# A change to a kernel

A Trainium2 kernel in raw Bass. Each change is traced through the code before it is run; then its result is given, and at the end why.

## The inputs

From the reference program:

~~~python
D_MODEL = 1024
BATCH = 1
SEQ = 512
DEPTH = 1
CTX_LEN = 256
GRID_W = 64
RET_HEADS = 8
RET_DK = 64
RET_DV = 64
QK_WIDTH = RET_HEADS * RET_DK
RET_WIDTH = RET_HEADS * RET_DV
RET_CHUNK = 128
ROPE_PAIRS_PER_AXIS = RET_DK // 4
ROPE_BASE = 10000.0
FNET_GROUPS = 4
FNET_GROUP_DIM = 128
FNET_WIDTH = FNET_GROUPS * FNET_GROUP_DIM
MIX_WIDTH = RET_WIDTH + FNET_WIDTH
Q_OFF = 0
K_OFF = Q_OFF + QK_WIDTH
V_OFF = K_OFF + QK_WIDTH
G_OFF = V_OFF + RET_WIDTH
F_OFF = G_OFF + RET_WIDTH
IN_WIDTH = F_OFF + FNET_WIDTH
PEER_HEADS = 8
PEER_D_KEY = 256
PEER_N_KEYS = 128
PEER_N_EXPERTS = PEER_N_KEYS * PEER_N_KEYS
PEER_TOPK = 16
PEER_BLOCK = 128
N_MOD = 6
EPS = 1e-6
kernel_name = 'hybrid_retention_fnet_peer_dit_layer'
_drawn_inputs = setup_inputs
def setup_inputs(seed: int = 0) -> dict:
    key = jax.random.key(seed)
    ks = jax.random.split(key, 24)
    f32 = jnp.float32
    def nrm(k, shape, scale):
        return jax.random.normal(k, shape, f32) * scale
    def gain(k, shape):
        return 1.0 + 0.05 * jax.random.normal(k, shape, f32)
    base_decay = -(5.0 + jnp.arange(RET_HEADS, dtype=f32)) * np.float32(np.log(2.0))
    return {
        'x': nrm(ks[0], (BATCH, SEQ, D_MODEL), 1.0),
        'c': nrm(ks[1], (BATCH, D_MODEL), 1.0),
        'ctx': nrm(ks[2], (BATCH, CTX_LEN, D_MODEL), 1.0),
        'c_ctx': nrm(ks[3], (D_MODEL,), 1.0),
        'w_ada': nrm(ks[4], (DEPTH, D_MODEL, N_MOD * D_MODEL), 0.5 * D_MODEL ** -0.5),
        'b_ada': nrm(ks[5], (DEPTH, N_MOD * D_MODEL), 0.01),
        'norm_pre_mix': gain(ks[6], (DEPTH, D_MODEL)),
        'norm_post_mix': gain(ks[7], (DEPTH, D_MODEL)),
        'w_in': nrm(ks[8], (DEPTH, D_MODEL, IN_WIDTH), D_MODEL ** -0.5),
        'ret_decay_fwd': base_decay[None, :] + nrm(ks[9], (DEPTH, RET_HEADS), 0.05),
        'ret_decay_bwd': base_decay[None, :] + nrm(ks[10], (DEPTH, RET_HEADS), 0.05),
        'ret_norm_gain': gain(ks[11], (DEPTH, RET_WIDTH)),
        'w_out': nrm(ks[12], (DEPTH, MIX_WIDTH, D_MODEL), MIX_WIDTH ** -0.5),
        'norm_pre_ffn': gain(ks[13], (DEPTH, D_MODEL)),
        'norm_post_ffn': gain(ks[14], (DEPTH, D_MODEL)),
        'peer_w_query': nrm(ks[15], (DEPTH, D_MODEL, PEER_HEADS * PEER_D_KEY), D_MODEL ** -0.5),
        'peer_sub_keys_1': nrm(ks[16], (DEPTH, PEER_N_KEYS, PEER_D_KEY // 2), (PEER_D_KEY // 2) ** -0.5),
        'peer_sub_keys_2': nrm(ks[17], (DEPTH, PEER_N_KEYS, PEER_D_KEY // 2), (PEER_D_KEY // 2) ** -0.5),
        'peer_u': nrm(ks[18], (DEPTH, PEER_N_EXPERTS, D_MODEL), D_MODEL ** -0.5),
        'peer_v': nrm(ks[19], (DEPTH, PEER_N_EXPERTS, D_MODEL), D_MODEL ** -0.5),
    }
def setup_inputs(seed=0):
    import zlib
    import numpy as np
    out = dict(_drawn_inputs(seed))
    spreads = {}
    factors = {'norm_post_ffn': 3.984}
    for name, (base, spread) in spreads.items():
        noise = np.random.default_rng([zlib.crc32(name.encode()), seed]).standard_normal(out[name].shape)
        drawn = base * np.exp(spread * noise) if base else spread * noise
        out[name] = jnp.asarray(drawn.astype(out[name].dtype))
    for name, factor in factors.items():
        out[name] = (out[name] * factor).astype(out[name].dtype)
    return out
~~~

## The kernel

This version passes the check below. Parts that the changes do not touch are left out, as marked.

~~~python
from contextlib import ExitStack
import math
import numpy as np
import concourse.bass as bass
from concourse import mybir
F32 = mybir.dt.float32
F32R = mybir.dt.float32r
U32 = mybir.dt.uint32
F16 = mybir.dt.float16
ALU = mybir.AluOpType
ACT = mybir.ActivationFunctionType
AX = mybir.AxisListType.X
P = 128
D = 1024
KC = D // P
N = 512
TB = N // P
NCTX = 256
CB = NCTX // P
GRID_W = 64
# ... lines 21 to 26 left out
PH = 8
TOPK = 16
CAND = 64
PICKS = PH * TOPK
KEYS = 128
EB = 128
# ... lines 33 to 36 left out
OUT_UNITS = ((0, 2), (0, 3), (1, 2), (1, 3), (0, 0), (0, 1), (1, 0), (1, 1))
Q_BANKS = (0, 1)
ND = 384
TD = ND // P
TOP_ORDER = (3, 0, 1, 2)
# ... lines 42 to 49 stand in the diff
CHUNK_STEPS = CHUNK // TOK_STEP
CHUNKS = ND // CHUNK
GRP = 8
GROUPS_V = EB // GRP
BUFS = 2
# ... lines 55 to 89 stand in the diff
def plan_units():
    units = []
    for piece in (1, 2, 4, 0, 3):
        units += [("in", piece * W512, j) for j in range(4)]
    units += [("out", half * W512, j) for half, j in OUT_UNITS]
    units += [("q", c * P, 0) for c in range(2 * PH)]
    return units
def build(nc, x, ctxt, cols, w_ada, w_in, w_out, w_q, keys, u_t, u_nat, v_nat, rope, dft, dft_small, ident_in,
# ... lines 98 to 101 left out
    with es:
        def sem(name):
            return es.enter_context(nc.semaphore(name))
        base = 16896
        K = 1024
        rA = base
        rC = rA + 32 * K
        rH = rC + 16 * K
        rD = rH + 8 * K
        rE = rD + 16 * K
        rJ = rE + 32 * K
# ... lines 113 to 118 left out
        def at(name, offset, shape, dt=F32):
            return nc.alloc_sbuf_tensor_at(name, [P] + shape, dt, offset=offset)
# ... lines 121 to 128 left out
        dft_hi = at("dft_hi", rA, [2 * TB, N], F32R)
# ... lines 130 to 136 left out
        dft_raw = at("dft_raw", rC, [2 * TB, N])
# ... lines 138 to 141 left out
        part_acc = [at(f"part_acc{g}", (rH if g < 2 else rF) + 4 * K * (g % 2), [D]) for g in range(4)]
        diag = at("diag", rG + 8 * K, [2, D])
        xT = at("xT", rA + 16 * K, [KC, N])
        cxT = at("cxT", rB + 8 * K, [KC, NCTX])
        gate = at("gate", rH, [TB, W512])
        gg_both = at("gg_both", rB + 8 * K, [2, D])
        gg_last = at("gg_last", rH + 4 * K, [D])
# ... lines 149 to 156 stand in the diff
        y_lo = at("y_lo", rE + 8 * K, [2, 2, N], F32R)
        scores = at("scores", rE, [HEADS, N])
        picks = at("picks", rE + 16 * K, [3, TB, PICKS])
        onehot = at("onehot", rE + 16 * K, [2, 3, TOK_STEP, P], F16)
        one_plain = at("one_plain", rE + 28 * K, [2, TOK_STEP, P], F16)
        rope_tmp = at("rope_tmp", rJ, [2, 2, W512])
        cx = at("cx", rJ + 8 * K, [CB, D])
        four_hi = at("four_hi", rJ, [GROUPS, N], F32R)
        four_lo = at("four_lo", rJ + 8 * K, [GROUPS, N], F32R)
        q_t = at("q_t", rJ, [2, N])
        w_f32 = at("w_f32", rJ + 4 * K, [ND])
        picks_h = at("picks_h", rJ + 6 * K, [4, ND, 2], F16)
# ... lines 169 to 176 stand in the diff
        cv_sb = at("cv_sb", rG + 8 * K, [CB, W512])
        ck_sb = at("ck_sb", rG + 12 * K, [CB, W512])
# ... lines 179 to 199 left out
        grp_g = at("grp_g", rF, [BUFS, GRP, ND])
        grp_w = at("grp_w", rF + 24 * K, [BUFS, CHUNKS, GRP, CHUNK])
# ... lines 202 to 208 left out
        ones = small("ones", [P])
# ... lines 210 to 238 left out
        sp_w = small("sp_w", [PICKS])
        sp_act = small("sp_act", [PICKS])
        sp_coef = small("sp_coef", [PICKS])
# ... lines 242 to 245 left out
        ps = es.enter_context(nc.psum_tensor("ps", [P, 8, 512], F32))
        y_banks = ps[:].rearrange("p (t h) n -> p t (h n)", h=2)
        wide = y_banks[:, TB - 1, :]
        eq = ps[:, 2:6, :].rearrange("p b n -> p (b n)").rearrange("p (h k a) -> p h k a", h=PH, k=TOPK)
        cols_in, ident_ld, x_in, cx_in = sem("cols_in"), sem("ident_ld"), sem("x_in"), sem("cx_in")
        rope_in, tail_in, dft_in, x_again = sem("rope_in"), sem("tail_in"), sem("dft_in"), sem("x_again")
# ... lines 252 to 254 left out
        ada_used, split_hi, split_lo, split_used = (
            sem("ada_used"), sem("split_hi"), sem("split_lo"), sem("split_used"))
        iotas, silu_done, lg_step = sem("iotas"), sem("silu_done"), sem("lg_step")
        ada_done, rows_out, modc_done, part_done = sem("ada_done"), sem("rows_out"), sem("modc_done"), sem("part_done")
        mod2_sum, mod2_step, diag_done, gg_sum = sem("mod2_sum"), sem("mod2_step"), sem("diag_done"), sem("gg_sum")
# ... lines 260 to 265 left out
        proj_taken, f_rest, rope_step = sem("proj_taken"), sem("f_rest"), sem("rope_step")
        dft_r, dft_l = sem("dft_r"), sem("dft_l")
# ... lines 268 to 286 left out
        ptr_done, ptr_taken = sem("ptr_done"), sem("ptr_taken")
        blk_in = [sem(f"blk_in{i}") for i in range(U_RING)]
        u_hi, act_done, gelu_done = sem("u_hi"), sem("act_done"), sem("gelu_done")
# ... lines 290 to 296 stand in the diff
        cur_done, oh_done, w_mm, w_evac = sem("cur_done"), sem("oh_done"), sem("w_mm"), sem("w_evac")
        w_stored = [sem("w_stored0"), sem("w_stored1")]
        v_hi, v_lo, coef_done, coef_r, coef_l, v_mm = (
            sem("v_hi"), sem("v_lo"), sem("coef_done"), sem("coef_r"), sem("coef_l"), sem("v_mm"))
        grp_in = [sem(f"grp_in{i}") for i in range(BUFS)]
# ... lines 302 to 322 left out
        n_proj = 5
# ... lines 324 to 326 left out
        parts = 4 * KC
# ... lines 328 to 334 left out
        def _(sp):
# ... lines 336 to 349 left out
            for kc in range(KC):
                sp.dma_start(ada_w[kc][:], w_ada[kc * P:(kc + 1) * P, 0:2 * D]).then_inc(ada_in[kc], 16)
            for n in range(n_units):
                if n == 8:
                    sp.dma_start(dft_raw[:], dft).then_inc(dft_in, 16)
# ... lines 355 to 363 left out
            def load_u(b):
                if b >= U_RING:
                    sp.wait_ge(u_lo, b - U_RING + 1)
                sp.dma_start(blk_raw[b % U_RING][:], u_t[b:b + 1, :, :].rearrange("a p n -> p (a n)"),
                             ).then_inc(blk_in[b % U_RING], 16)
            def store_w(chunk, piece):
                e = EB // CHUNK_STEPS
                dst = w_dram[chunk:chunk + 1, :, :].rearrange("a p n -> p (a n)")
                sp.dma_start(dst[:, piece * (e * CHUNK):(piece + 1) * (e * CHUNK)],
                             w_stage[:, chunk % 2, piece * e:(piece + 1) * e, :].rearrange("p b t -> p (b t)"),
                             ).then_inc(w_stored[chunk % 2], 16)
            def load_v(b):
                if b >= U_RING:
                    sp.wait_ge(v_lo, b - U_RING + 1)
                else:
                    sp.wait_ge(u_lo, EB - U_RING + b + 1)
                sp.dma_start(blk_raw[b % U_RING][:], v_nat[b * P:(b + 1) * P, :]).then_inc(blk_in[b % U_RING], 16)
# ... lines 381 to 388 left out
            for b in range(EB):
                if b + U_RING < EB:
                    load_u(b + U_RING)
# ... lines 392 to 398 stand in the diff
                        store_w(stored // CHUNK_STEPS, stored % CHUNK_STEPS)
                        stored += 1
            assert stored == CHUNKS * CHUNK_STEPS
            for half in range(2):
                sp.wait_ge(w_stored[half], 16 * CHUNK_STEPS * (CHUNKS // 2))
# ... lines 404 to 412 left out
        def _(pool):
            pool.iota(iota_b[:], [[1, P]], base=0, channel_multiplier=0,
                      allow_small_or_imprecise_dtypes=True).then_inc(iotas, 1)
            pool.iota(iota_k[:], [[1, TOPK]], base=0, channel_multiplier=0,
                      allow_small_or_imprecise_dtypes=True).then_inc(iotas, 1)
            pool.iota(ck_pos[:, 0, :], [[-P, CB]], base=NCTX - 1, channel_multiplier=-1,
                      allow_small_or_imprecise_dtypes=True).then_inc(iotas, 1)
            pool.iota(ck_pos[:, 1, :], [[P, CB]], base=0, channel_multiplier=1,
                      allow_small_or_imprecise_dtypes=True).then_inc(iotas, 1)
            pool.iota(delta[:], [[1, P]], base=0, channel_multiplier=-1,
                      allow_small_or_imprecise_dtypes=True).then_inc(iotas, 1)
            pool.iota(pos_rows[:, 0, :], [[1, P]], base=1, channel_multiplier=0,
                      allow_small_or_imprecise_dtypes=True).then_inc(iotas, 1)
            pool.iota(pos_rows[:, 1, :], [[-1, P]], base=P, channel_multiplier=0,
                      allow_small_or_imprecise_dtypes=True).then_inc(iotas, 1)
            pool.memset(ones[:], 1.0).then_inc(iotas, 1)
            pool.memset(blocks[:], 0.0).then_inc(iotas, 1)
            pool.wait_ge(iotas, 9)
            for a in range(2):
                pool.memset(blocks[64 * a:64 * a + 64, 64 * a:64 * a + 64], 1.0).then_inc(iotas, 1)
            pool.wait_ge(iotas, 11)
            pool.memset(row_start[:, 0:1], 0.0).then_inc(iotas, 1)
            for i0, i1, at0, width in ((1, 4, 16, 8), (4, 8, 40, 4), (8, 16, 56, 1)):
                pool.iota(row_start[:, i0:i1], [[width, i1 - i0]], base=at0, channel_multiplier=0,
                          allow_small_or_imprecise_dtypes=True).then_inc(iotas, 1)
            pool.iota(low_bits[:], [[0, 1]], base=15, channel_multiplier=0).then_inc(iotas, 1)
            pool.wait_ge(split_used, 16)
            pool.memset(state[0][:, 0, :, :], 0.0).then_inc(iotas, 1)
            pool.memset(state[1][:, 0, :, :], 0.0).then_inc(iotas, 1)
            def rest(b):
                pool.wait_ge(u_hi, b + 1)
# ... lines 444 to 454 stand in the diff
                rest(b)
                for k in due:
# ... lines 457 to 463 left out
            for i in (0, 2):
# ... lines 465 to 467 left out
                pool.tensor_tensor(fin[:, tb, :], fin[:, tb, :], x2_back[:, tb, :], ALU.add).then_inc(fin_done[1], 1)
        @block.scalar
        def _(act):
# ... lines 471 to 480 left out
            def squares(srcs, to, first):
                for m, (src, bank) in enumerate(srcs):
                    if first + m:
                        act.wait_ge(sq_done, first + m)
# ... lines 485 to 498 left out
            def round_full(src, dst, m):
                act.wait_ge(full_done, m + 1)
                act.activation(dst, src, ACT.Copy).then_inc(full_hi, 1)
            for kc in range(KC):
                act.wait_ge(tr_done, 2 * kc + 1)
                act.activation(xT[:, kc, :], ps[:, 4 + 2 * kc % 4, :], ACT.Copy).then_inc(xt_taken, 1)
            act.wait_ge(ada_done, 1)
            act.activation(mod_rows[0:2, 0:D], ps[0:2, 0:2, :].rearrange("p a n -> p (a n)"),
                           ACT.Copy).then_inc(rows_out, 1)
            def round_unit(n):
# ... lines 509 to 518 left out
                act.activation(ws_hi[slot(s)][:], raw[:, n % RAW, :], ACT.Copy).then_inc(split_hi, 1)
            def take_piece(p):
                act.wait_ge(split_used, 4 * p + 4)
                for tb in range(TB):
                    src = ps[:, x_banks[p][tb], :]
                    dst, f = [(k_sb[:, tb, :], ACT.Copy), (v_sb[:, tb, :], ACT.Copy), (f_hi[:, tb, :], ACT.Copy),
                              (q_sb[:, tb, :], ACT.Copy), (gate[:, tb, :], ACT.Silu)][p]
                    act.activation(dst, src, f).then_inc(proj_taken, 1)
                for cb in range(CB if p < 2 else 0):
# ... lines 528 to 537 stand in the diff
                            round_full(xT[:, kc, :], hT_hi[:, kc, :], 2 * kc)
                            round_full(cxT[:, kc, :], cT_hi[:, kc, :], 2 * kc + 1)
                if 0 < p < n_proj - 1:
                    take_piece(p - 1)
# ... lines 542 to 559 stand in the diff
            def round_y(g):
                for t in range(2):
# ... lines 562 to 564 left out
                    act.activation(y_hi[:, g % 2, t, :], ps[:, 2 * g + t, :], ACT.Copy).then_inc(y_r, 1)
            def round_four(g):
                act.wait_ge(dft2_done, g + 1)
                act.activation(four_hi[:, g, :], ps[:, 2 * g, :], ACT.Copy).then_inc(four_r, 1)
# ... lines 569 to 582 left out
            act.wait_ge(iotas, 7)
# ... lines 584 to 646 left out
            def take_q(m):
# ... lines 648 to 650 left out
                act.activation(q_t[:, m % 2, :], ps[:, Q_BANKS[m % 2], :], ACT.Copy).then_inc(q_taken, 1)
# ... lines 652 to 656 left out
            def round_u(b, used, used_value):
                act.wait_ge(blk_in[b % U_RING], 16 * (b // U_RING + 1))
                act.wait_ge(used, used_value)
                act.activation(ws_hi[b % 2][:], blk_raw[b % U_RING][:], ACT.Copy).then_inc(u_hi, 1)
            def gelu(b):
                act.wait_ge(act_done, b + 1)
                if b >= 2:
                    act.wait_ge(g_out[b % 2], 16 * (b // 2))
# ... lines 665 to 670 stand in the diff
                              g_dram[:, g * GRP * ND:(g + 1) * GRP * ND]).then_inc(grp_in[buf], 16)
                act.dma_start(grp_w[:, buf, :, :, :].rearrange("p a b t -> p a (b t)"),
                              w_dram[:, :, g * GRP * CHUNK:(g + 1) * GRP * CHUNK].rearrange("a p n -> p a n"),
                              ).then_inc(grp_in[buf], 16)
            def take_w(q):
                chunk, k = divmod(q, CHUNK_STEPS)
                if k == 0 and chunk >= 2:
                    act.wait_ge(w_stored[chunk % 2], 16 * CHUNK_STEPS * (chunk // 2))
                act.wait_ge(w_mm, q + 1)
                for r in range(2):
                    t0 = TOK_STEP * k + 4 * r
# ... lines 682 to 687 stand in the diff
            take_q(2 * PH - 1)
            for b in range(EB):
                if b + 2 < EB:
                    round_u(b + 2, act_done, b + 1)
                gelu(b)
                if b == EXP_AT:
                    act.wait_ge(top_step, search_steps)
# ... lines 695 to 721 stand in the diff
                            act.wait_ge(g_out[half], 16 * (EB // 2))
                    load_group(b // GRP + BUFS - 1)
# ... lines 724 to 726 left out
            act.wait_ge(v_lo, EB)
            for i, tb in enumerate(FIN_ORDER):
                if tb < TD:
                    act.wait_ge(v_whole, tb + 1)
                else:
                    act.wait_ge(rows_used, 2 * PICKS)
# ... lines 733 to 738 left out
        def _(dve):
            dve.wait_ge(silu_done, 1)
            steps = [0]
            def lgs(ins):
                steps[0] += 1
                ins.then_inc(lg_step, 1)
# ... lines 745 to 756 left out
            dve.wait_ge(iotas, 7)
# ... lines 758 to 871 left out
            def scan(d):
# ... lines 873 to 875 left out
                for n in range(TB):
# ... lines 877 to 883 left out
                    for a in range(2):
                        own = blocks_of(ps[:, n, :], a)
                        if n:
                            ins = dve.tensor_tensor(blocks_of(new, a), blocks_of(new, a), own, ALU.add)
                        else:
                            ins = dve.tensor_copy(blocks_of(new, a), own)
# ... lines 890 to 1048 left out
            for m in range(KC + 1):
                if m < KC:
# ... lines 1051 to 1054 left out
                    dve.tensor_scalar(full2[:, m % 2, :], ps[:, 2 + m % 4, :], mod2_a[:, m:m + 1], mod2[:, 1, m:m + 1],
                                      ALU.mult, ALU.add).then_inc(full_done, 1)
# ... lines 1057 to 1065 left out
            def step(ins, wait=True):
                n[0] += 1
                ins.then_inc(top_step, 1)
# ... lines 1069 to 1095 left out
                    rest_unit(28 + m)
                    take_pair(m - 3)
# ... lines 1098 to 1105 stand in the diff
                    best_keys((tb,), (k,), [(h, a) for h in range(PH) for a in range(2)], between)
                first, second = tv[k][:, 0, :, :], tv[k][:, 1, :, :]
                for i0, i1, at0, width in ((0, 1, 0, 16), (1, 4, 16, 8), (4, 8, 40, 4), (8, 16, 56, 1)):
                    shape = [P, PH, i1 - i0, width]
                    dst = cand[:, :, at0:at0 + (i1 - i0) * width].rearrange("p h (i j) -> p h i j", j=width)
                    step(dve.tensor_tensor(dst, first[:, :, i0:i1].unsqueeze(3).broadcast_to(shape),
                                           second[:, :, 0:width].unsqueeze(2).broadcast_to(shape), ALU.add), i0 == 8)
                top16([cand[:, h, :] for h in range(PH)], [first[:, h, :] for h in range(PH)],
                      [cp[:, h * TOPK:(h + 1) * TOPK] for h in range(PH)], PH, between)
                step(dve.tensor_scalar(cp_at[:, 0, :], cp[:], 56, 2, ALU.is_ge, ALU.mult))
                step(dve.scalar_tensor_tensor(cp_at[:, 1, :], cp[:], 40, cp_at[:, 0, :], ALU.is_ge, ALU.add))
                step(dve.scalar_tensor_tensor(cp_at[:, 2, :], cp[:], 16, cp_at[:, 1, :], ALU.is_ge, ALU.add))
                step(dve.tensor_tensor(cp_at[:, 3, :], low_bits[:].broadcast_to([P, PICKS]), cp_at[:, 2, :],
                                       ALU.logical_shift_right))
                step(dve.tensor_tensor(cp_at[:, 4, :], cp[:], cp_at[:, 3, :], ALU.bitwise_and))
                step(dve.tensor_copy(cpf[:, 0, :], cp[:]), False)
                step(dve.tensor_copy(cpf[:, 1, :], cp_at[:, 4, :]), False)
                step(dve.tensor_copy(tif[:, 1, :, :], ti[k][:, 1, :, :]), False)
                step(dve.tensor_copy(tif[:, 0, :, 0:1], ti[k][:, 0, :, 0:1]), False)
                step(dve.tensor_tensor(tif[:, 0, :, 1:TOPK], ti[k][:, 0, :, 1:TOPK], ti[k][:, 0, :, 0:TOPK - 1],
                                       ALU.subtract), False)
                step(dve.tensor_copy(sm[:, 0:PH], first[:, :, 0]))
                for half in range(2):
                    step(dve.tensor_tensor(eq.rearrange("p h k a -> p (h k) a"),
                                           cpf[:, half, :].unsqueeze(2).broadcast_to([P, PICKS, TOPK]),
                                           (iota_k if half else row_start)[:].unsqueeze(1).broadcast_to([P, PICKS, TOPK]),
                                           ALU.is_equal if half else ALU.is_ge))
                    step(dve.tensor_tensor(eq, eq, tif[:, half, :, :].unsqueeze(2).broadcast_to([P, PH, TOPK, TOPK]),
                                           ALU.mult))
                    step(dve.tensor_reduce(picks[:, half, tb, :], eq.rearrange("p h k a -> p (h k) a"), AX, ALU.add))
                    between()
                step(dve.tensor_tensor(picks[:, 2, tb, :].rearrange("p (h k) -> p h k", h=PH), first,
                                       sm[:, 0:PH].unsqueeze(2).broadcast_to([P, PH, TOPK]), ALU.subtract))
            rows_done = [0]
            def some_rows(count):
# ... lines 1141 to 1153 stand in the diff
                              ALU.add).then_inc(soft_step, 1)
            dve.wait_ge(soft_step, 1)
# ... lines 1156 to 1160 left out
            dve.tensor_copy(sp_w[:], picks[:, 2, TD, :]).then_inc(sp_w_done, 1)
            def twice(row):
                return row.unsqueeze(2).broadcast_to([P, ND, 2])
            for r in range(2):
                dve.wait_ge(ptr_done, r + 1)
                dve.tensor_copy(picks_h[:, r, :, :], twice(ps[:, 2 + r, 0:ND])).then_inc(ptr_taken, 1)
            dve.wait_ge(ptr_done, 3)
            dve.tensor_scalar(w_f32[:], ps[:, 4, 0:ND], W_SCALE, None, ALU.mult).then_inc(ptr_taken, 1)
            dve.wait_ge(ptr_taken, 3)
            dve.tensor_copy(picks_h[:, 2, :, :], twice(w_f32[:])).then_inc(ptr_taken, 1)
            dve.wait_ge(ptr_taken, 4)
            dve.tensor_tensor(picks_h[:, 3, :, :], twice(w_f32[:]), picks_h[:, 2, :, :], ALU.subtract).then_inc(ptr_taken, 1)
            dve.wait_ge(ptr_taken, 5)
# ... lines 1174 to 1177 left out
            def one_hots(q):
# ... lines 1179 to 1182 left out
                if q >= 2:
                    dve.wait_ge(w_mm, q - 1)
                    dve.wait_ge(oh_done, q - 1)
# ... lines 1186 to 1188 left out
                dve.tensor_tensor(pairs(onehot[:, p, 0, :, :]), pairs(one_plain[:, p, :, :]), over_keys(2), ALU.mult)
                dve.tensor_tensor(pairs(onehot[:, p, 1, :, :]), pairs(one_plain[:, p, :, :]), over_keys(3),
# ... lines 1191 to 1203 stand in the diff
                for _ in range(count):
                    mix_row(mixed[0])
                    mixed[0] += 1
# ... lines 1207 to 1210 left out
            for b in range(PART_A, EB):
                if b == REST_DVE:
                    dve.wait_ge(u_lo, REST_DVE)
                if b >= REST_DVE:
                    rest_u(b)
# ... lines 1216 to 1231 stand in the diff
                                  grp_g[:, buf, k, :].rearrange("p (a t) -> p a t", t=CHUNK),
                                  grp_w[:, buf, :, k, :], ALU.mult).then_inc(coef_done, 1)
            def rests(b):
                p = b % V_RING
                dve.wait_ge(v_hi, b + 1)
                dve.tensor_tensor(vs_lo[p][:], blk_raw[b % U_RING][:], vs_hi[p][:].bitcast(F32),
                                  ALU.subtract).then_inc(v_lo, 1)
                dve.wait_ge(coef_r, b + 1)
                dve.tensor_tensor(coef_lo[:, p, :], coef[:, b % 2, :], coef_hi[:, p, :].bitcast(F32),
                                  ALU.subtract).then_inc(coef_l, 1)
# ... lines 1242 to 1248 stand in the diff
                dve.wait_ge(ysq_done, TB + i + 1)
                dve.tensor_scalar(ss[:, tb:tb + 1], ss[:, tb:tb + 1], 1.0 / D, EPS, ALU.mult, ALU.add).then_inc(yms_done, 1)
# ... lines 1251 to 1255 left out
                if i % 2:
                    dve.wait_ge(y_scaled, TB + i + 1)
                    dve.tensor_tensor(fin[:, tb, :], fin[:, tb, :], x2_back[:, tb, :], ALU.add).then_inc(fin_done[0], 1)
        @block.tensor
        def _(pe):
# ... lines 1261 to 1304 left out
            def transpose_pair(m):
                if m >= 4:
                    pe.wait_ge(qk_taken, m - 3)
                for tb in range(TB):
# ... lines 1309 to 1324 stand in the diff
                if d:
                    pe.wait_ge(st_taken, 2 * TB)
                else:
                    pe.wait_ge(proj_taken, 20)
# ... lines 1329 to 1339 left out
            for p in range(n_proj):
                for j in range(4):
                    s = 4 * p + j
# ... lines 1343 to 1350 stand in the diff
                    rows_of = [(hT_hi, hT_lo, tb, x_banks[p][tb]) for tb in range(TB)]
                    rows_of += [(cT_hi, cT_lo, cb, c_banks[p][cb]) for cb in range(len(c_banks[p]))]
                    for r, (th, tl, tb, bank) in enumerate(rows_of):
                        if j == 0 and bank_free[p][r]:
                            pe.wait_ge(proj_taken, bank_free[p][r])
                        if p == 4 and j == 0 and r == 0:
                            pe.wait_ge(mod2_step, 1)
                        for kk in range(2):
                            kc = 2 * j + kk
                            if p == 4:
                                col = slice(tb * P, (tb + 1) * P)
                                last = split_mm(ps[:, bank, :], hi[:, kk, col], lo[:, kk, col], th[:, kc, :],
                                                tl[:, kc, :], kc == 0, kc == KC - 1)
# ... lines 1364 to 1369 stand in the diff
            for m in range(4):
                transpose_pair(m)
# ... lines 1372 to 1374 left out
            def dft1(g):
                for t in range(2):
# ... lines 1377 to 1381 left out
                    else:
                        pe.wait_ge(proj_taken, 24)
# ... lines 1384 to 1459 left out
            def out_part(s, tb, start, stop):
                half, j = OUT_UNITS[s - 20]
# ... lines 1462 to 1516 left out
            def query_part(m, kc):
# ... lines 1518 to 1522 left out
                if kc == KC - 1:
                    last.then_inc(split_used, 1)
# ... lines 1525 to 1537 left out
            def products(b, p, free):
                pe.wait_ge(u_lo, b + 1)
                if free is not None:
                    pe.wait_ge(gelu_done, free)
                hi = ws_hi[p][:].rearrange("p (c n) -> p c n", c=KC)
                lo = ws_lo[p][:].rearrange("p (c n) -> p c n", c=KC)
                for kc in range(KC):
                    last = split_mm(ps[:, p, 0:ND], hi[:, kc, :], lo[:, kc, :], hT_hi[:, kc, 0:ND], hT_lo[:, kc, 0:ND],
                                    kc == 0, kc == KC - 1)
                last.then_inc(act_done, 1)
            def spread(q, p, free):
                pe.wait_ge(oh_done, q + 1)
                if free is not None:
                    pe.wait_ge(w_evac, free)
                for t in range(TOK_STEP):
                    o = ps[:, 2 + t // 4, (t % 4) * P:(t % 4 + 1) * P]
                    for r in range(2):
                        last = pe.matmul(o, onehot[:, p, 2, t, :], onehot[:, p, r, t, :], start=r == 0, stop=r == 1)
# ... lines 1556 to 1572 stand in the diff
                return j // 8 * 7 + j % 8
            for j in range(16):
                part(j, PART_A + j, q0(j), 2 * q0(j) if q0(j) else None)
            with pe.Fori(1, STEPS // 14) as i:
                for j in range(16):
                    part(j, 16 * i + (PART_A + j), 14 * i + q0(j), 28 * i + 2 * q0(j))
            for j in range(STEPS // 14 * 16, PART_END - PART_A):
                part(j, PART_A + j, q0(j), 2 * q0(j))
            with pe.Fori(PART_END // 2, EB // 2) as i:
                for p in range(2):
# ... lines 1583 to 1589 stand in the diff
                        last = split_mm(ps[:, 2 * tb + half, :], coef_hi[:, p, tok], coef_lo[:, p, tok],
                                        vs_hi[p][:, col], vs_lo[p][:, col], first, final)
                    if final:
# ... lines 1593 to 1599 stand in the diff
                mix_experts(p, p, first=p == 0)
            with pe.Fori(1, EB // V_RING - 1) as i:
                for p in range(V_RING):
                    mix_experts(V_RING * i + p, p)
            for p in range(V_RING):
                mix_experts(EB - V_RING + p, p, final=p == V_RING - 1)
def tables():
    rows = N // GRID_W
# ... lines 1608 to 1623 left out
    return rope, np.ascontiguousarray(big.astype(f)), np.ascontiguousarray(small.astype(f)), np.eye(P, dtype=f)
# ... lines 1625 to 1643 left out
def kernel(**inputs):
# ... lines 1645 to 1650 left out
    g_dram = nc.dram_tensor("g_dram", [P, EB * ND + 1024], F32).ap()
    w_dram = nc.dram_tensor("w_dram", [CHUNKS, P, EB * CHUNK], F32).ap()
# ... lines 1653 to 1656 left out
~~~

## The check

Each version is built for the chip and then run in the instruction-level simulator with its race detector on. The run must end, and the outputs must be finite and agree with the reference within bounds. A version can fail by a data race, a semaphore race, a deadlock, NaN or inf, wrong values, a read of memory that it has not written, or a refusal by the build. The simulator fills memory that was never written with NaN and refuses most reads of bytes that still belong to an earlier tile.

## Change 1, to the kernel above

~~~diff
--- before.py
+++ after.py
@@ -42,8 +42,8 @@
 FIN_ORDER = (3, 0, 1, 2)
 TOK_STEP = 8
 STEPS = ND // TOK_STEP
-PART_A = 46
-EXP_AT = PART_A - 4
+PART_A = 54
+EXP_AT = PART_A - 3
 REST_DVE = PART_A + 2
 PART_END = PART_A + STEPS // 7 * 8 + STEPS % 7
 CHUNK = 64
@@ -55,35 +55,46 @@
 U_RING = 4
 V_RING = 4
 G_RING = 6
+G_EARLY = 9
 W_SCALE = 2.0 ** 14
 def spreads_after(b):
     if not PART_A <= b < PART_END or (b - PART_A) % 8 == 7:
         return None
     return (b - PART_A) // 8 * 7 + (b - PART_A) % 8
-EARLY_BLOCKS = 2
-SEARCH_ROWS = 12
+SEARCH_ROWS = ((0,) * 12, (0,) * 12, (1,) * 12, (1, 2) * 6)
 EARLY_ROWS = 6
-MIX_FROM = 122
+FIRST_ROWS = sum(map(sum, SEARCH_ROWS)) + EARLY_ROWS
+STORED_AT = PART_END + CHUNK_STEPS
+V_ACT = 11
+MIX_V = V_ACT + 3
 def share(count, i, n):
     return (i + 1) * count // n - i * count // n
 def act_rows(b):
-    if b < PART_A:
+    if b < PART_A or PART_END <= b < STORED_AT:
         return 0
     if b < PART_END:
         return 3 if spreads_after(b) is None else 1
-    late = PICKS - EARLY_BLOCKS * SEARCH_ROWS - EARLY_ROWS - STEPS - 3 * (PART_END - PART_A - STEPS)
-    return share(late, b - PART_END, MIX_FROM - PART_END) if b < MIX_FROM else 0
+    if b >= EB:
+        return 1 if b < EB + V_ACT else 0
+    late = PICKS - V_ACT - FIRST_ROWS - STEPS - 3 * (PART_END - PART_A - STEPS)
+    return share(late, b - STORED_AT, EB - STORED_AT)
 def mix_rows(b):
-    if b < MIX_FROM or b >= 2 * EB - 4:
-        return 0
-    if b < EB:
-        return 1
-    late = PICKS - (EB - MIX_FROM)
-    return share(late, b - EB, EB - 4)
+    return share(PICKS, b - MIX_V, EB - 4 - MIX_V) if MIX_V <= b < EB - 4 else 0
+def row_slot(k):
+    return k % (G_EARLY if k < FIRST_ROWS else G_RING)
+def row_turn(k):
+    return sum(row_slot(i) == row_slot(k) for i in range(k))
+def row_behind(k):
+    return max([i for i in range(k) if row_slot(i) == row_slot(k)], default=None)
 def gathers_at():
-    used = [14 + 9 * k // 8 for k in range(EARLY_BLOCKS * SEARCH_ROWS)] + [PART_A - 3] * EARLY_ROWS
-    used += [b for b in range(PART_A, EB) for _ in range(act_rows(b))]
-    first = [used[k - G_RING] + 2 if k >= G_RING else 10 + k for k in range(PICKS)]
+    third = sum(SEARCH_ROWS[2])
+    used = [19 + 5 * k // 4 for k in range(third)] + [34 + k for k in range(sum(SEARCH_ROWS[3]))]
+    used += [PART_A - 2] * EARLY_ROWS + [b for b in range(PART_A, EB + V_ACT) for _ in range(act_rows(b))]
+    first = []
+    for k in range(PICKS):
+        due = max(14 + k, used[k] - 5)
+        behind = row_behind(k)
+        first.append(due if behind is None else max(due, used[behind] + 2))
     return [[k for k in range(PICKS) if first[k] == b] for b in range(REST_DVE)]
 C_C, C_BADA, C_NPM, C_NPF, C_POST, C_RET, C_DECP, C_DECH, C_END = 0, 16, 64, 72, 80, 96, 100, 108, 124
 ROPE_KINDS = 6
@@ -149,8 +160,8 @@
         raw = at("raw", rD, [RAW, D])
         blk_raw = [at(f"blk_raw{i}", (rD, rD + 4 * K, rC, rC + 4 * K)[i], [D]) for i in range(U_RING)]
         g_buf = at("g_buf", rD + 8 * K, [2, ND])
-        row_at = (rH, rJ, rJ + 12 * K, rD + 12 * K, rC + 8 * K, rC + 12 * K)
-        rows = [at(f"rows{i}", row_at[i], [D]) for i in range(G_RING)]
+        row_at = (rH, rJ, rJ + 12 * K, rD + 12 * K, rC + 8 * K, rC + 12 * K, rJ + 8 * K, rE + 22 * K, rE + 26 * K)
+        rows = [at(f"rows{i}", row_at[i], [D]) for i in range(G_EARLY)]
         ws_hi = [at(f"ws_hi{i}", rE + 8 * K * i, [D], F32R) for i in range(SPLIT)]
         ws_lo = [at(f"ws_lo{i}", rE + 8 * K * i + 4 * K, [D], F32R) for i in range(SPLIT)]
         y_hi = at("y_hi", rE, [2, 2, N], F32R)
@@ -169,8 +180,8 @@
         coef = at("coef", rE + 16 * K, [2, ND])
         coef_hi = at("coef_hi", rE + 19 * K, [V_RING, ND], F32R)
         coef_lo = at("coef_lo", rE + 25 * K, [V_RING, ND], F32R)
-        vs_hi = [at(f"vs_hi{i}", (rE, rE + 8 * K, rA + 16 * K, rA + 24 * K)[i], [D], F32R) for i in range(V_RING)]
-        vs_lo = [at(f"vs_lo{i}", (rE, rE + 8 * K, rA + 16 * K, rA + 24 * K)[i] + 4 * K, [D], F32R) for i in range(V_RING)]
+        vs_hi = [at(f"vs_hi{i}", (rJ + 4 * K, rE, rE + 8 * K, rA + 16 * K)[i], [D], F32R) for i in range(V_RING)]
+        vs_lo = [at(f"vs_lo{i}", (rJ + 4 * K, rE, rE + 8 * K, rA + 16 * K)[i] + 4 * K, [D], F32R) for i in range(V_RING)]
         q_sb = at("q_sb", rF, [TB, W512])
         k_sb = at("k_sb", rF + 8 * K, [TB, W512])
         v_sb = at("v_sb", rG, [TB, W512])
@@ -290,7 +301,7 @@
         u_lo = sem("u_lo")
         x2_out, x2_in, h2_done, ids_done = (
             sem("x2_out"), sem("x2_in"), sem("h2_done"), sem("ids_done"))
-        rows_in = [sem(f"rows_in{i}") for i in range(G_RING)]
+        rows_in = [sem(f"rows_in{i}") for i in range(G_EARLY)]
         rows_used, sp_w_done, sp_gelu, sp_coef_done = (
             sem("rows_used"), sem("sp_w_done"), sem("sp_gelu"), sem("sp_coef_done"))
         g_out = [sem("g_out0"), sem("g_out1")]
@@ -392,7 +403,7 @@
                 else:
                     load_v(b + U_RING - EB)
                 q = spreads_after(b)
-                for _ in range(2 if b >= PART_END else q is not None and q >= CHUNK_STEPS):
+                for _ in range(b >= PART_END or q is not None and q >= CHUNK_STEPS):
                     if stored < CHUNKS * CHUNK_STEPS:
                         if stored % CHUNK_STEPS == 0:
                             sp.wait_ge(w_evac, 2 * CHUNK_STEPS * (stored // CHUNK_STEPS + 1))
@@ -444,11 +455,11 @@
                 pool.tensor_tensor(ws_lo[b % 2][:], blk_raw[b % U_RING][:], ws_hi[b % 2][:].bitcast(F32),
                                    ALU.subtract).then_inc(u_lo, 1)
             def gather(k):
-                if k >= G_RING:
-                    pool.wait_ge(rows_used, k - G_RING + 1)
-                pool.indirect_dma_start(rows[k % G_RING][:], None, u_nat if k < PICKS else v_nat,
+                if row_behind(k) is not None:
+                    pool.wait_ge(rows_used, row_behind(k) + 1)
+                pool.indirect_dma_start(rows[row_slot(k)][:], None, u_nat if k < PICKS else v_nat,
                                         bass.IndirectOffsetOnAxis(ids[:, k % PICKS:k % PICKS + 1], 0),
-                                        ).then_inc(rows_in[k % G_RING], 16)
+                                        ).then_inc(rows_in[row_slot(k)], 16)
             begun = False
             placed = gathers_at()
             for b, due in enumerate(placed):
@@ -528,10 +539,16 @@
                     src = ps[:, c_banks[p][cb], :]
                     act.activation([ck_sb, cv_sb][p][:, cb, :], src, ACT.Copy,
                                    scale=[DH ** -0.5, 1.0][p]).then_inc(proj_taken, 1)
+            def round_dft(m):
+                act.wait_ge(split_used, 4 * (n_proj - 1) + m + 1)
+                act.activation(dft_hi[:, 2 * m:2 * m + 2, :], dft_raw[:, 2 * m:2 * m + 2, :], ACT.Copy).then_inc(dft_r, 1)
             for p in range(n_proj):
                 for j in range(4):
                     if p == n_proj - 1 and j == 2:
                         take_piece(p - 1)
+                    if p == n_proj - 1 and j == 3:
+                        act.wait_ge(dft_in, 16)
+                        round_dft(0)
                     round_unit(4 * p + j)
                     if p == 0:
                         for kc in range(2 * j, 2 * j + 2):
@@ -542,18 +559,13 @@
             def take_pair(m):
                 act.wait_ge(qk_tr, m + 1)
                 act.activation((kT if m < 4 else qT)[:, m % 4, :], ps[:, m % 4, :], ACT.Copy).then_inc(qk_taken, 1)
-            def round_dft(m):
-                act.activation(dft_hi[:, 2 * m:2 * m + 2, :], dft_raw[:, 2 * m:2 * m + 2, :], ACT.Copy).then_inc(dft_r, 1)
-            act.wait_ge(dft_in, 16)
-            act.wait_ge(split_used, 4 * n_proj)
-            round_dft(0)
+            round_dft(1)
+            round_dft(2)
             for m in range(4):
                 take_pair(m)
-            round_dft(1)
+            round_dft(3)
             for m in range(4, 8):
                 take_pair(m)
-            round_dft(2)
-            round_dft(3)
             act.wait_ge(tail_in, 32)
             act.activation(dfs_hi[:], dfs_raw[:], ACT.Copy).then_inc(dft_r, 1)
             take_piece(n_proj - 1)
@@ -665,6 +677,14 @@
                 act.activation(g_buf[:, b % 2, :], ps[:, b % 2, 0:ND], ACT.Gelu).then_inc(gelu_done, 1)
                 act.wait_ge(gelu_done, b + 1)
                 act.dma_start(g_dram[:, b * ND:(b + 1) * ND], g_buf[:, b % 2, :]).then_inc(g_out[b % 2], 16)
+            def load_first_g(piece):
+                k = slice(piece * GRP // 2, (piece + 1) * GRP // 2)
+                act.dma_start(grp_g[:, 0, k, :].rearrange("p k n -> p (k n)"),
+                              g_dram[:, k.start * ND:k.stop * ND]).then_inc(grp_in[0], 16)
+            def load_first_w(piece):
+                a = slice(2 * piece, 2 * piece + 2)
+                act.dma_start(grp_w[:, 0, a, :, :].rearrange("p a b t -> p a (b t)"),
+                              w_dram[a, :, 0:GRP * CHUNK].rearrange("a p n -> p a n")).then_inc(grp_in[0], 16)
             def load_group(g):
                 buf = g % BUFS
                 act.dma_start(grp_g[:, buf, :, :].rearrange("p k n -> p (k n)"),
@@ -682,6 +702,19 @@
                     src = ps[:, 2 + r, :].rearrange("p (t b) -> p b t", t=4)
                     act.activation(w_stage[:, chunk % 2, :, t0:t0 + 4], src, ACT.Copy,
                                    scale=1.0 / W_SCALE).then_inc(w_evac, 1)
+            def round_v(b):
+                act.wait_ge(blk_in[b % U_RING], 16 * ((EB + b) // U_RING + 1))
+                if b == 0:
+                    act.wait_ge(oh_done, STEPS)
+                elif b == 1:
+                    act.wait_ge(act_done, EB - 1)
+                elif b < V_RING:
+                    act.wait_ge(act_done, EB)
+                else:
+                    act.wait_ge(v_mm, b - V_RING + 1)
+                act.activation(vs_hi[b % V_RING][:], blk_raw[b % U_RING][:], ACT.Copy).then_inc(v_hi, 1)
+                act.wait_ge(coef_done, b + 1)
+                act.activation(coef_hi[:, b % V_RING, :], coef[:, b % 2, :], ACT.Copy).then_inc(coef_r, 1)
             round_u(0, *unit_used(n_units - 4))
             take_q(2 * PH - 2)
             round_u(1, *unit_used(n_units - 3))
@@ -695,27 +728,20 @@
                     act.activation(picks[:, 2, :, :], picks[:, 2, :, :], ACT.Exp).then_inc(exp_done, 1)
                 if spreads_after(b) is not None:
                     take_w(spreads_after(b))
-                if b == MIX_FROM - 1:
+                if b in (STORED_AT - 4, STORED_AT - 2):
+                    act.wait_ge(w_stored[0], 16 * CHUNK_STEPS * (CHUNKS // 2))
+                    load_first_g((b - STORED_AT + 4) // 2)
+                if EB - 7 <= b < EB - 4:
+                    act.wait_ge(w_stored[1], 16 * CHUNK_STEPS * (CHUNKS // 2))
+                    load_first_w(b - EB + 7)
+                if b == EB - 2:
+                    round_v(0)
+            for b in range(EB):
+                if b:
+                    round_v(b)
+                if b == MIX_V - 1:
                     act.wait_ge(rows_used, PICKS)
                     act.activation(sp_act[:], sp_act[:], ACT.Gelu).then_inc(sp_gelu, 1)
-                if b == EB - 6:
-                    for half in range(2):
-                        act.wait_ge(w_stored[half], 16 * CHUNK_STEPS * (CHUNKS // 2))
-                    for g in range(BUFS - 1):
-                        load_group(g)
-            def round_v(b):
-                act.wait_ge(blk_in[b % U_RING], 16 * ((EB + b) // U_RING + 1))
-                if b < 2:
-                    act.wait_ge(act_done, EB - 1 + b)
-                elif b < V_RING:
-                    act.wait_ge(act_done, EB)
-                else:
-                    act.wait_ge(v_mm, b - V_RING + 1)
-                act.activation(vs_hi[b % V_RING][:], blk_raw[b % U_RING][:], ACT.Copy).then_inc(v_hi, 1)
-                act.wait_ge(coef_done, b + 1)
-                act.activation(coef_hi[:, b % V_RING, :], coef[:, b % 2, :], ACT.Copy).then_inc(coef_r, 1)
-            for b in range(EB):
-                round_v(b)
                 if b % GRP == 0 and b // GRP + BUFS - 1 < GROUPS_V:
                     if b // GRP + BUFS - 1 == GROUPS_V - 1:
                         for half in range(2):
@@ -1098,8 +1124,8 @@
             for m in range(2 * PH - 3, 2 * PH):
                 take_pair(m)
             def act_row(k):
-                dve.wait_ge(rows_in[k % G_RING], 16 * (k // G_RING + 1))
-                dve.tensor_tensor_reduce(rows[k % G_RING][:], rows[k % G_RING][:], wide, 1.0, 0.0, ALU.mult, ALU.add,
+                dve.wait_ge(rows_in[row_slot(k)], 16 * (row_turn(k) + 1))
+                dve.tensor_tensor_reduce(rows[row_slot(k)][:], rows[row_slot(k)][:], wide, 1.0, 0.0, ALU.mult, ALU.add,
                                          sp_act[:, k:k + 1]).then_inc(rows_used, 1)
             def search(tb, k, between):
                 if tb not in TOP_ORDER[0:2]:
@@ -1141,13 +1167,15 @@
                 for _ in range(count):
                     act_row(rows_done[0])
                     rows_done[0] += 1
+            def rows_between(counts):
+                left = iter(counts)
+                return lambda: some_rows(next(left))
             for i, tb in enumerate(TOP_ORDER):
-                search(tb, i % 2, (lambda: some_rows(1)) if i >= 2 else (lambda: None))
+                search(tb, i % 2, rows_between(SEARCH_ROWS[i]))
                 if tb == TD:
                     dve.scalar_tensor_tensor(ids[:], picks[:, 0, tb, :], 128.0, picks[:, 1, tb, :], ALU.mult,
                                              ALU.add).then_inc(ids_done, 1)
             assert n[0] == search_steps, (n[0], search_steps)
-            assert rows_done[0] == EARLY_BLOCKS * SEARCH_ROWS
             some_rows(EARLY_ROWS)
             dve.wait_ge(exp_done, 1)
             dve.tensor_reduce(sm[:], picks[:, 2, :, :].rearrange("p b (h k) -> p (b h) k", h=PH), AX,
@@ -1191,13 +1219,13 @@
                                   ALU.mult).then_inc(oh_done, 1)
             def mix_row(k):
                 g = PICKS + k
-                dve.wait_ge(rows_in[g % G_RING], 16 * (g // G_RING + 1))
+                dve.wait_ge(rows_in[row_slot(g)], 16 * (row_turn(g) + 1))
                 if k == 0:
                     dve.wait_ge(rows_used, PICKS)
-                    ins = dve.tensor_scalar(wide, rows[g % G_RING][:], sp_coef[:, 0:1], None, ALU.mult)
+                    ins = dve.tensor_scalar(wide, rows[row_slot(g)][:], sp_coef[:, 0:1], None, ALU.mult)
                 else:
                     dve.wait_ge(rows_used, g)
-                    ins = dve.scalar_tensor_tensor(wide, rows[g % G_RING][:], sp_coef[:, k:k + 1], wide, ALU.mult, ALU.add)
+                    ins = dve.scalar_tensor_tensor(wide, rows[row_slot(g)][:], sp_coef[:, k:k + 1], wide, ALU.mult, ALU.add)
                 ins.then_inc(rows_used, 1)
             mixed = [0]
             def mix_some(count):
@@ -1216,16 +1244,10 @@
                 if spreads_after(b) is not None:
                     one_hots(spreads_after(b))
                 some_rows(act_rows(b))
-                if b == MIX_FROM:
-                    dve.wait_ge(sp_gelu, 1)
-                    dve.tensor_tensor(sp_coef[:], sp_act[:], sp_w[:], ALU.mult).then_inc(sp_coef_done, 1)
-                    dve.wait_ge(sp_coef_done, 1)
-                mix_some(mix_rows(b))
-            assert rows_done[0] == PICKS
             def coefficients(b):
                 buf, k = b // GRP % BUFS, b % GRP
                 if k == 0:
-                    dve.wait_ge(grp_in[buf], 32 * (b // (GRP * BUFS) + 1))
+                    dve.wait_ge(grp_in[buf], 32 * (b // (GRP * BUFS) + 1) + (48 if buf == 0 else 0))
                 if b >= 2:
                     dve.wait_ge(coef_l, b - 1)
                 dve.tensor_tensor(coef[:, b % 2, :].rearrange("p (a t) -> p a t", t=CHUNK),
@@ -1242,7 +1264,13 @@
             for b in range(EB):
                 coefficients(b)
                 rests(b)
-                mix_some(mix_rows(EB + b))
+                some_rows(act_rows(EB + b))
+                if b == MIX_V:
+                    dve.wait_ge(sp_gelu, 1)
+                    dve.tensor_tensor(sp_coef[:], sp_act[:], sp_w[:], ALU.mult).then_inc(sp_coef_done, 1)
+                    dve.wait_ge(sp_coef_done, 1)
+                mix_some(mix_rows(b))
+            assert rows_done[0] == PICKS
             assert mixed[0] == PICKS
             dve.wait_ge(x2_in, 16)
             for i, tb in enumerate(FIN_ORDER):
@@ -1309,16 +1337,18 @@
                     src = (k_sb if m < 4 else q_sb)[:, tb, (m % 4) * P:(m % 4 + 1) * P]
                     last = pe.transpose(ps[:, m % 4, tb * P:(tb + 1) * P], src, ident[:])
                 last.then_inc(qk_tr, 1)
-            def sum_parts():
-                pe.wait_ge(part_done, parts)
-                pe.wait_ge(iotas, 8)
-                pe.wait_ge(proj_taken, 16)
-                pe.wait_ge(f_rest, TB)
-                for g in range(4):
-                    for c in range(KC):
-                        last = pe.matmul(ps[:, 4, g * KC + c:g * KC + c + 1], part_acc[g][:, c * P:(c + 1) * P],
-                                         ones[:, 0:1], start=True, stop=True)
-                last.then_inc(mod2_sum, 1)
+            def sum_parts(first, last):
+                if first == 0:
+                    pe.wait_ge(part_done, parts)
+                    pe.wait_ge(iotas, 8)
+                    pe.wait_ge(proj_taken, 16)
+                    pe.wait_ge(f_rest, TB)
+                for u in range(first, last):
+                    g, c = divmod(u, KC)
+                    ins = pe.matmul(ps[:, 4, u:u + 1], part_acc[g][:, c * P:(c + 1) * P], ones[:, 0:1], start=True,
+                                    stop=True)
+                if last == parts:
+                    ins.then_inc(mod2_sum, 1)
             def states(d):
                 pe.wait_ge(ckw_done, CB * (d + 1))
                 pe.wait_ge(kw_done, (TB - 1) * (d + 1))
@@ -1343,8 +1373,6 @@
                     pe.wait_ge(split_lo, s + 1)
                     if p == 0:
                         pe.wait_ge(full_lo, 4 * j + 4)
-                    if p == 3 and j == 3:
-                        sum_parts()
                     if p == 4 and j in (1, 2):
                         states(j - 1)
                     hi, lo = unit_k(s)
@@ -1364,6 +1392,9 @@
                                 continue
                             last = split_mm(ps[:, bank, :], th[:, kc, tb * P:(tb + 1) * P], tl[:, kc, tb * P:(tb + 1) * P],
                                             hi[:, kk, :], lo[:, kk, :], kc == 0, kc == KC - 1)
+                        if p == 3 and j:
+                            i = TB * (j - 1) + tb
+                            sum_parts(i * parts // (3 * TB), (i + 1) * parts // (3 * TB))
                     last.then_inc(split_used, 1)
             pe.wait_ge(rope_step, 5 * TB)
             pe.wait_ge(st_taken, 4 * TB)
@@ -1556,17 +1587,20 @@
                 last.then_inc(w_mm, 1)
             for b in range(2):
                 products(b, b, None)
-            with pe.Fori(1, PART_A // 2) as i:
+            with pe.Fori(1, PART_A // 2 - 1) as i:
                 for p in range(2):
                     products(2 * i + p, p, 2 * i + (p - 1))
+            products(PART_A - 2, 0, PART_A - 3)
             pe.wait_ge(soft_step, 3)
             for r in range(3):
                 for tb in range(TD):
                     last = pe.transpose(ps[:, 2 + r, tb * P:(tb + 1) * P], picks[:, r, tb, :], ident[:])
                 last.then_inc(ptr_done, 1)
-            pe.wait_ge(ptr_taken, 3)
+            products(PART_A - 1, 1, PART_A - 2)
             def part(j, blk, q, free):
                 products(blk, j % 2, blk - 1)
+                if j == 0 and free is None:
+                    pe.wait_ge(ptr_taken, 3)
                 if j % 8 < 7:
                     spread(q, q0(j) % 2, free)
             def q0(j):
@@ -1583,7 +1617,9 @@
                     products(2 * i + p, p, 2 * i + (p - 1))
             def mix_experts(b, p, first=False, final=False):
                 pe.wait_ge(coef_l, b + 1)
-                for tb in range(TD):
+                for tb in (1, 2, 0) if first else range(TD):
+                    if first and tb == 0:
+                        pe.wait_ge(gelu_done, EB)
                     for half in range(2):
                         tok = slice(tb * P, (tb + 1) * P)
                         col = slice(half * 512, half * 512 + 512)
@@ -1593,7 +1629,6 @@
                         last.then_inc(v_whole, 1)
                 if not final:
                     last.then_inc(v_mm, 1)
-            pe.wait_ge(gelu_done, EB)
             pe.wait_ge(w_evac, 2 * STEPS)
             pe.wait_ge(oh_done, STEPS)
             for p in range(V_RING):
~~~

### Trace

1. The diff, in order.
 - Constants: PART_A 54, EXP_AT 51, REST_DVE 56, PART_END 54+48+6=108, STORED_AT 116, MIX_V 14. Row slots become 9 for the first 36 rows, then 6.
 - SBUF: three new `rows` tiles (rJ+8K, rE+22K, rE+26K). `vs_hi`/`vs_lo` move to rJ+4K, rE, rE+8K, rA+16K.
 - Semaphores: nine `rows_in`. SP stores one piece per trip after PART_END.
 - Pool: `gather` uses `row_slot`, `row_behind`.
 - ScalarE: `round_dft` moves earlier; the first group loads split (`load_first_g`, `load_first_w`); `round_v(0)` moves to b=126; gelu of `sp_act` moves to the V loop.
 - VectorE: search rows, `grp_in` target, last act rows and all mix rows move to the V loop.
 - TensorE: `sum_parts` spread over p=3; ptr transposes between products 52 and 53; first `mix_experts` takes tb 1, 2, 0.

2. Row counts. FIRST_ROWS = 12+18+6 = 36. Blocks 54..107 give 48+18 = 66; `late` = 128-11-36-48-18 = 15 over blocks 116..127; the V loop gives 11. The sum is 128, so `rows_done[0] == PICKS` holds. `mix_rows` shares 128 over b=14..123, which meets the other assert.

3. Can a row slot be refilled early, or a turn be miscounted? Row 36 has slot 0; the row behind is 27, so Pool waits `rows_used` 28. Row 42 has slot 0 behind row 36 and waits 37. `row_turn` counts every earlier row of the slot, so the target 16*(turn+1) is exact. Gathers placed before block 56 are rows 0..41 (row 41 at 55, row 42 at 56), a prefix. Row 35 is due at 50 and waits `rows_used` 27, which VectorE reaches during the last search without needing Pool's later rests. No cycle shows. The gathers after block 56 are in left-out lines.

4. New row bytes. `rows7` and `rows8` take rE+22K..30K, above `picks` (rE+16K..22K) and inside `onehot`/`one_plain`. Their last use is rows 34 and 35, on VectorE before `exp_done`; one-hots come later on the same engine after `dve.wait_ge(ptr_taken, 5)`, whose increments come from later VectorE work. `rows6` against `picks_h` (rJ+6K..12K) closes the same way. Scratch in left-out lines is not judged.

5. The V ring. `vs[0]` covers rJ+4K..12K, over `w_f32` and `picks_h`; `act.wait_ge(oh_done, STEPS)` follows their last reader. `vs[1]` on ws 0 waits `act_done` 127, past block 126; `vs[2]` and `vs[3]` wait 128. Does `round_v(0)` at b=126 deadlock on `coef_done`? VectorE needs `u_hi` 128, issued at b=125, and `grp_in[0]`, issued by b=123. TensorE's product 127 needs `gelu_done` 126, already issued. It goes through.

6. Group loads. `load_first_g` adds 32 and `load_first_w` 48, so 80 = 32+48, as awaited; group 2 brings 112, the b=16 target. SP stores pieces 0..39 by block 107 and 40..47 at 108..115, before the waits at 112 and 121 in program order. `g_dram` blocks 0..7 are covered by the `g_out` waits in `gelu`. The first mix step writes banks 2 to 5 after `w_evac`, and banks 0, 1 only after `gelu_done` 128.

7. `round_dft(m)` waits `split_used` 17+m and writes 4 KiB at rA+4mK, the size of two kc slices, the two that unit 16+m consumes. Whether `hT_hi` lies there is left out. The wait for 17 before `round_unit(19)` needs unit 16 only, whose rounding is already issued.

8. `sum_parts` now runs after each tb of p=3, j=1..3, with i = 4*(j-1)+tb. First trip i=0 is units 0..1; a middle one, i=5, is units 13..15; the last, i=11, is 11*32//12 = 29 to 32. All 32 columns of bank 4 are written once. The first call waits `proj_taken` 16, made by `take_piece(2)` after `round_unit(15)`. TensorE has then posted `split_used` 13. A ring of three or more lets unit 15 through; the value of SPLIT is left out.

9. Which increment covers the last call? Inside `sum_parts` the matmul result is the local `ins`; the outer `last` remains the preceding `split_mm`. So `last.then_inc(split_used, 1)` for unit 15 is attached to that `split_mm`, while units 29..31 stand after it in TensorE's queue. Before the change the whole of `sum_parts` ran ahead of unit 15's products, so `split_used` 16 covered it. Now 16 does not cover these three reads.

10. Who overwrites what they read? Units 29..31 have g=3, c=5..7. `part_acc[3]` is at rF+4K; c=5 starts 2560 bytes in, so the reads are rF+6656..8192. `q_sb` is at rF with 2 KiB per tb (512 fp32 columns), so `q_sb[:, 3, :]` is rF+6144..8192. The bytes overlap.

11. Does another wait order ScalarE behind them? `take_piece(3)` runs at p=4, j=2 and opens with `act.wait_ge(split_used, 4 * p + 4)`, that is 16. Its four copies have no further wait; the fourth writes `q_sb[:, 3, :]`. The roundings of units 16 and 17 come before it; reuse of a ring slot by unit 17 cannot ask beyond unit 15 with a ring of two or more. The only increment on the late reads is `mod2_sum`, whose consequence `mod2_step` is awaited by TensorE for unit 16; no printed ScalarE wait before the copy takes it. The Trainium skill, on PSUM, says an engine-attached update fires when its own instruction completes, and matmuls complete in program order; hence the increment says nothing of later matmuls. The suspicion stands: a read and a write of the same SBUF bytes are unordered.

12. Weighing. The row rings, V ring, group counts and asserts close on printed lines; SPLIT and some layouts are unseen. The missing edge in steps 9 to 11 exists on every schedule and is met in the projection phase, long before the PEER changes. In time the reads may well finish first, so values might be right, but a race detector judges by ordering. The forecast is a data race between TensorE's last `part_acc[3]` reads and ScalarE's `q_sb` copy.

Verdict before the run: it fails with a data race (chance of passing: 10 in 100).

### Result

The version failed with a data race.

~~~text
RaceCondition: Single-core race (core 0)
WRITE(q_sb_134) without proper synchronization with prior op READ(part_acc3_80) which is PE instruction #606, but this WRITE is only synchronized with PE instructions through #605.
Prior Instruction I-8523 :  PE Matmult out=[dt.float32@ps_set+2077:[[4096, 128], [1, 1]]] in=[dt.float32@ones_171_set:[[128, 128], [1, 1]], dt.float32@part_acc3_80_set+640:[[1024, 128], [1, 128]]] start_tensor_calc=True stop_tensor_calc=True tile_size=(128, 128) tile_position=(0, 0) 
Current Instruction I-2265 : ACT Activation out=[dt.float32@q_sb_134_set+1536:[[2048, 128], [1, 512]]] in=[dt.float32@ps_set+1536:[[4096, 128], [1, 512]], 0, 1, 0] func=ActivationFunctionType.Copy  update:S[proj_taken]++1
~~~

## Trying a fix

Steps 9 to 11 found this. `ps_set+2077` is bank 4, column 29, and `part_acc3_80_set+640` is c=5: the first matmul of the last `sum_parts` call. `q_sb_134_set+1536` is the tb 3 copy. `split_used` 16 must follow those reads, so each call should precede its row's products.

~~~diff
--- before.py
+++ after.py
@@ -1382,4 +1382,7 @@
                         if j == 0 and bank_free[p][r]:
                             pe.wait_ge(proj_taken, bank_free[p][r])
+                        if p == 3 and j:
+                            i = TB * (j - 1) + tb
+                            sum_parts(i * parts // (3 * TB), (i + 1) * parts // (3 * TB))
                         if p == 4 and j == 0 and r == 0:
                             pe.wait_ge(mod2_step, 1)
@@ -1393,7 +1396,4 @@
                             last = split_mm(ps[:, bank, :], th[:, kc, tb * P:(tb + 1) * P], tl[:, kc, tb * P:(tb + 1) * P],
                                             hi[:, kk, :], lo[:, kk, :], kc == 0, kc == KC - 1)
-                        if p == 3 and j:
-                            i = TB * (j - 1) + tb
-                            sum_parts(i * parts // (3 * TB), (i + 1) * parts // (3 * TB))
                     last.then_inc(split_used, 1)
             pe.wait_ge(rope_step, 5 * TB)
~~~

The calls still spread over twelve rows, but columns 29 to 31 now precede the tb 3 products of unit 15, whose last matmul raises `split_used` to 16. The first call still waits with 13 posted, so no new circular wait arises. Bank 4 sees the same writes. The remaining risk is a later fault that this race hid, likely in the earlier `round_dft` or the moved row and V buffers, whose neighbours are partly left out. Chance of passing: 77 in 100.

The patched version passed the check.

The run confirms that the patch cures the race and that it hid no other fault that this check finds; the patched version was not run on a chip. All twelve calls stay spread over the rows, but the first call's waits now hold back unit 13's tb 0 products, an overlap given up. The last call alone needed the move. A ScalarE wait for `mod2_sum` before the copies of `take_piece(3)` is another place to mend.

## Why change 1 failed

The rule that decides the case is on the PSUM page of the Trainium skill: an attached update fires when its own instruction completes, and matmuls complete in program order. Before change 1 the whole of `sum_parts` stood ahead of unit 15's products, so their increment covered it. A chip lacks the same edge, but three other `q_sb` copies run first, so whether data is actually corrupted there is unclear.

The trace in hindsight. The forecast before the first run was right. Step 9 decided it by seeing that `ins` is separate from `last`; steps 10 and 11 hold and gave the overlapping bytes and the insufficient wait. Steps 3, 4, 7, 8 and 11 leaned in part on left-out lines (later gathers, scratch, the place of `hT_hi`, SPLIT, the waits in `round_unit`). The patched version keeps every other part of the change, so for the simulator its pass settles these doubts: no deadlock at `proj_taken` 16, and no race in the row slots, the V ring or the early `round_dft`.

To carry over. When a block of matmuls is split up and interleaved with others, check which matmul carries the semaphore increment that a later overwriter of their operands waits for: matmuls issued after it are not covered.
